# A change to a kernel

A Trainium2 kernel in Tile for eight cores. Each change is traced through the code before it is run; then its result is given, and at the end why.

## The inputs

From the reference program:

~~~python
D_MODEL = 2048
BATCH = 1
SEQ = 1024
DEPTH = 1
CHUNK = 64
EPS = 1e-6
S5_WIDTH = D_MODEL // 2
S5_GROUP = 16
S5_GROUPS = S5_WIDTH // S5_GROUP
S5_STATE = 64
S5_DT_MIN = 1e-3
S5_DT_MAX = 1e-1
RET_HEADS = 8
RET_WIDTH = D_MODEL // 2
RET_V_HEAD = RET_WIDTH // RET_HEADS
RET_QK_HEAD = RET_V_HEAD // 2
RET_QK = RET_HEADS * RET_QK_HEAD
ROPE_BASE = 10000.0
COL_SIZES = (S5_WIDTH, S5_WIDTH, RET_QK, RET_QK, RET_WIDTH, RET_WIDTH, D_MODEL, D_MODEL)
IN_COLS = 2 * S5_WIDTH + 2 * RET_QK + 2 * RET_WIDTH + 2 * D_MODEL
SPLIT_IDX = (S5_WIDTH,
             2 * S5_WIDTH,
             2 * S5_WIDTH + RET_QK,
             2 * S5_WIDTH + 2 * RET_QK,
             2 * S5_WIDTH + 2 * RET_QK + RET_WIDTH,
             2 * S5_WIDTH + 2 * RET_QK + 2 * RET_WIDTH,
             2 * S5_WIDTH + 2 * RET_QK + 2 * RET_WIDTH + D_MODEL)
kernel_name = "hybrid_s5_retention_gated_block"
_drawn_inputs = setup_float32
def setup_float32(seed: int = 0) -> dict:
    key = jax.random.key(0)
    ks = jax.random.split(key, 20)
    f32 = jnp.float32
    nrm = lambda k, s: jax.random.normal(k, s, f32)
    x = nrm(ks[0], (BATCH, SEQ, D_MODEL))
    norm_pre = 1.0 + 0.01 * nrm(ks[1], (DEPTH, D_MODEL))
    w_in = nrm(ks[2], (DEPTH, D_MODEL, IN_COLS)) * D_MODEL ** -0.5
    lam_re = -0.5 + 0.01 * nrm(ks[3], (DEPTH, S5_GROUPS, S5_STATE))
    lam_im = (math.pi * jnp.arange(S5_STATE, dtype=f32))[None, None, :] + 0.01 * nrm(ks[4], (DEPTH, S5_GROUPS, S5_STATE))
    log_step = jax.random.uniform(ks[5], (DEPTH, S5_GROUPS), f32, math.log(S5_DT_MIN), math.log(S5_DT_MAX))
    s5_b_re = nrm(ks[6], (DEPTH, S5_GROUPS, S5_STATE, S5_GROUP)) * (2 * S5_GROUP) ** -0.5
    s5_b_im = nrm(ks[7], (DEPTH, S5_GROUPS, S5_STATE, S5_GROUP)) * (2 * S5_GROUP) ** -0.5
    s5_c_re = nrm(ks[8], (DEPTH, S5_GROUPS, S5_GROUP, S5_STATE)) * (2 * S5_STATE) ** -0.5
    s5_c_im = nrm(ks[9], (DEPTH, S5_GROUPS, S5_GROUP, S5_STATE)) * (2 * S5_STATE) ** -0.5
    s5_d = nrm(ks[10], (DEPTH, S5_WIDTH))
    w_glu = nrm(ks[11], (DEPTH, S5_WIDTH, S5_WIDTH)) * S5_WIDTH ** -0.5
    b_glu = 0.01 * nrm(ks[12], (DEPTH, S5_WIDTH))
    w_proj_s5 = nrm(ks[13], (DEPTH, S5_WIDTH, D_MODEL)) * S5_WIDTH ** -0.5
    w_proj_ret = nrm(ks[14], (DEPTH, RET_WIDTH, D_MODEL)) * RET_WIDTH ** -0.5
    w_out = nrm(ks[15], (DEPTH, D_MODEL, D_MODEL)) * D_MODEL ** -0.5
    norm_post = 1.0 + 0.01 * nrm(ks[16], (DEPTH, D_MODEL))
    return {"x": x, "norm_pre": norm_pre, "w_in": w_in, "lam_re": lam_re, "lam_im": lam_im,
            "log_step": log_step, "s5_b_re": s5_b_re, "s5_b_im": s5_b_im, "s5_c_re": s5_c_re,
            "s5_c_im": s5_c_im, "s5_d": s5_d, "w_glu": w_glu, "b_glu": b_glu,
            "w_proj_s5": w_proj_s5, "w_proj_ret": w_proj_ret, "w_out": w_out, "norm_post": norm_post}
def setup_float32(seed=0):
    import zlib
    import numpy as np
    out = dict(_drawn_inputs(seed))
    spreads = {}
    factors = {'norm_pre': 10.707,
     'lam_re': 64.0,
     'lam_im': 17.397,
     'log_step': 18.164,
     's5_b_re': 34.561,
     's5_b_im': 33.483,
     's5_c_re': 34.828,
     's5_c_im': 35.524,
     'b_glu': 28.37,
     'norm_post': 46.858}
    for name, (base, spread) in spreads.items():
        noise = np.random.default_rng([zlib.crc32(name.encode()), seed]).standard_normal(out[name].shape)
        drawn = base * np.exp(spread * noise) if base else spread * noise
        out[name] = __import__('jax').numpy.asarray(drawn.astype(out[name].dtype))
    for name, factor in factors.items():
        out[name] = (out[name] * factor).astype(out[name].dtype)
    return out
def setup_inputs():
    return {k: jnp.asarray(v).astype(jnp.bfloat16) for k, v in setup_float32(0).items()}
~~~

## The kernel

This version passes the check below.

~~~python
import math
import numpy as np
import ml_dtypes
import concourse.bass as bass
from concourse import mybir
BF = mybir.dt.bfloat16
F32 = mybir.dt.float32
AF = mybir.ActivationFunctionType
OP = mybir.AluOpType
AX = mybir.AxisListType
G8 = [list(range(8))]
CORES = ("core_a", "core_b", "hbm")
EPS = 1e-6
MAGIC = 12582912.0
TWO_PI = 2.0 * math.pi
C1 = 6.28125
C2 = float(np.float32(TWO_PI - 6.28125))
C3 = float(TWO_PI - 6.28125 - C2)
INV2PI = 1.0 / TWO_PI
KV = list(range(9)) + list(range(7, -1, -1))
NK = len(KV)
def input_shard_spec():
    return {
        "lam_re": (None, CORES, None),
        "lam_im": (None, CORES, None),
        "log_step": (None, CORES),
        "s5_b_re": (None, CORES, None, None),
        "s5_b_im": (None, CORES, None, None),
        "s5_c_re": (None, CORES, None, None),
        "s5_c_im": (None, CORES, None, None),
        "s5_d": (None, CORES),
        "w_glu": (None, None, CORES),
        "b_glu": (None, CORES),
        "w_proj_s5": (None, None, CORES),
        "w_proj_ret": (None, None, CORES),
        "w_out": (None, None, CORES),
        "norm_post": (None, CORES),
    }
def _consts():
    p = np.arange(128)
    cb = np.zeros((128, 2432), np.float32)
    cb[:, 0:128] = np.eye(128)
    perm = np.zeros((128, 128))
    for base in (0, 64):
        for d in range(32):
            perm[base + d + 32, base + d] = -1.0
            perm[base + d, base + d + 32] = 1.0
    cb[:, 128:256] = perm
    cb[:, 256:384] = 1.0 / 128.0
    inv = 10000.0 ** (-np.arange(0, 64, 2, dtype=np.float64) / 64)
    ang = inv[(p % 32)][:, None] * np.arange(1024)[None, :]
    sc = np.where(p < 64, 1.0, 0.125)[:, None]
    cb[:, 384:1408] = np.cos(ang) * sc
    cb[:, 1408:2432] = np.sin(ang) * sc
    g = np.log1p(-np.exp2(-5.0 - np.arange(8)))
    i = np.arange(128)
    hb = np.zeros((8, 128, 256), np.float32)
    same = (i[:, None] // 64) == (i[None, :] // 64)
    dist = np.abs(i[:, None] - i[None, :])
    keep = same | (i[:, None] < i[None, :])
    for h in range(8):
        hb[h, :, 0:128] = np.where(keep, np.exp(dist * g[h]), 0.0)
        hb[h, :, 128:256] = np.exp((i + 1.0) * g[h])[None, :]
    hf = np.zeros((8, 128, 2), np.float32)
    for h in range(8):
        hf[h, :, 0] = np.exp((127.0 - i) * g[h])
        hf[h, :, 1] = np.exp(128.0 * g[h])
    cf = np.zeros((128, 4 + NK + 128), np.float32)
    cf[:, 0] = np.where(p < 64, math.pi / 2, 0.0)
    cf[:, 1] = np.where(p < 64, 0.0, -math.pi / 2)
    cf[:, 2] = np.where(p < 64, 1.0, -1.0)
    cf[:, 3] = EPS
    cf[:, 4:4 + NK] = np.array(KV)[None, :]
    cf[:, 4 + NK:] = np.arange(128)[None, :]
    bf = ml_dtypes.bfloat16
    return cb.astype(bf), hb.astype(bf), hf, cf
def kernel(tc, ins, outs):
    nc = tc.nc
    out = outs[0]
    cb_np, hb_np, hf_np, cf_np = _consts()
    cb_d = nc.inline_tensor(cb_np, name="cst_common")
    hb_d = nc.inline_tensor(hb_np, name="cst_head_b")
    hf_d = nc.inline_tensor(hf_np, name="cst_head_f")
    cf_d = nc.inline_tensor(cf_np, name="cst_f")
    sy, sc, ve, gp, te = nc.sync, nc.scalar, nc.vector, nc.gpsimd, nc.tensor
    with tc.sbuf_pool(name="sb", bufs=1) as sb, tc.psum_pool(name="ps", bufs=8) as pp:
        cnt = [0]
        TAGS = dict(
            w4=(5, "w_u w_qk w_v w_zs w_zr w_glu w_ps w_pr w_o0 w_o1"),
            w8=(4, "w_gs w_gr g_all0 g_all1 m_all0 m_all1"),
            hT=(4, "hT0 hT1 hT2 hT3 m_all2 m_all3 fa_c fa_d"),
            s4=(7, "bb x_my h_my hT_my ta tb argc kc ct_t st_t vv vt wv ort st trig x_res fa0 fa1 fa2 fa3"),
            s2=(8, "kth kzz kph kphr ktmp snk mt junk2 bba uT qk u2 gT zs_s zr_s qs_ k0 qx pm stb osq gsig kzt cw sw"),
            s1=(3, "c_s m0 m1 m2 m3 m4"),
            s1b=(4, "gm f0 f1 f2 f3 f4 ft jk"),
            pz=(5, "qj p_w pj_w kt zr yr ys"),
        )
        tag_of = {n: (t, b) for t, (b, ns) in TAGS.items() for n in ns.split()}
        def S(shape, dt, name):
            cnt[0] += 1
            if name in tag_of:
                t, b = tag_of[name]
                return sb.tile(shape, dt, name="%s_%d" % (name, cnt[0]), tag=t, bufs=b)
            return sb.tile(shape, dt, name=name)
        def bank(dt=F32):
            cnt[0] += 1
            return pp.tile([128, 512] if dt == F32 else [128, 1024], dt, name="b%d" % cnt[0], tag="bank")
        def after(inst, prev):
            tc.add_manual_dep(inst.ins, prev.ins.name, mybir.DependencyInfo(mybir.DependencyClass.Sync, mybir.DependencyReason.DATA), reason="load order")
            return inst
        with tc.manual_schedule(engines={mybir.EngineType.PE, mybir.EngineType.Activation, mybir.EngineType.DVE, mybir.EngineType.SP, mybir.EngineType.Pool}):
            pid = sy.partition_id()
            x_my = S([128, 2048], BF, "x_my")
            for n in range(2):
                sy.dma_start(out=x_my[:, n * 1024:(n + 1) * 1024], in_=ins["x"][0, bass.ds(pid * 128, 128), n * 1024:(n + 1) * 1024])
            warm = S([128, 2], F32, "warm")
            ve.memset(warm[:], 1.0)
            sc.activation(out=warm[:, 1:2], in_=warm[:, 0:1], func=AF.Sqrt)
            cb = S([128, 384], BF, "cb")
            sy.dma_start(out=cb[:], in_=cb_d[:, 0:384])
            ident, perm, ones = cb[:, 0:128], cb[:, 128:256], cb[:, 256:384]
            npre = S([16, 128], BF, "npre")
            sy.dma_start(out=npre[:], in_=ins["norm_pre"][0].rearrange("(k p) -> k p", p=128))
            cf = S([128, 4 + NK + 128], F32, "cf")
            sy.dma_start(out=cf[:], in_=cf_d[:])
            lamn = S([8, 4, 64], BF, "lamn")
            lsb = S([128, 8], BF, "lsb")
            sc.dma_start(out=lamn[:, 0, :], in_=ins["lam_re"][0])
            sc.dma_start(out=lamn[:, 2, :], in_=ins["lam_im"][0])
            sc.dma_start(out=lsb[:], in_=ins["log_step"][0:1, :].broadcast_to([128, 8]))
            cn = S([128, 4, 64], BF, "cn")
            sc.dma_start(out=cn[:, 0, :], in_=ins["s5_c_re"][0].rearrange("g h p -> (g h) p"))
            sc.dma_start(out=cn[:, 2, :], in_=ins["s5_c_im"][0].rearrange("g h p -> (g h) p"))
            w = ins["w_in"][0].rearrange("(k p) c -> p k c", p=128)
            w_u = S([128, 16, 128], BF, "w_u")
            w_qk = S([128, 16, 128], BF, "w_qk")
            w_v = S([128, 16, 128], BF, "w_v")
            def load_a(k0_, k1_, dep=None):
                ks = slice(k0_, k1_)
                for t, c, off, width in ((w_u, 0, 0, 128), (w_qk, 0, 2048, 64), (w_qk, 64, 2560, 64), (w_v, 0, 3072, 128)):
                    d = sy.dma_start(out=t[:, ks, c:c + width], in_=w[:, ks, bass.ds(pid * width + off, width)])
                    if dep is not None:
                        after(d, dep)
            load_a(0, 4)
            load_a(4, 8)
            bre = S([128, 8, 16], BF, "bre")
            bim = S([128, 8, 16], BF, "bim")
            for t, nm in ((bre, "s5_b_re"), (bim, "s5_b_im")):
                for hf_ in (0, 64):
                    sy.dma_start(out=t[hf_:hf_ + 64], in_=ins[nm][0].rearrange("g p h -> p g h"))
            def wcols(name, off, width, dep=None):
                t = S([128, 16, width], BF, name)
                d = sy.dma_start(out=t[:], in_=w[:, :, bass.ds(pid * width + off, width)])
                if dep is not None:
                    after(d, dep)
                return t
            eps = cf[:, 3:4]
            junk2 = S([128, 1024], BF, "junk2")
            junk = S([128, 1024], BF, "junk2")
            ssq = S([128, 4], F32, "ssq")
            for n in range(2):
                c0 = n * 1024
                sc.activation(out=junk[:, n * 512:(n + 1) * 512], in_=x_my[:, c0:c0 + 512], func=AF.Square, accum_out=ssq[:, n:n + 1])
                ve.scalar_tensor_tensor(out=junk2[:, n * 512:(n + 1) * 512], in0=x_my[:, c0 + 512:c0 + 1024], scalar=1.0, in1=x_my[:, c0 + 512:c0 + 1024],
                                        op0=OP.mult, op1=OP.mult, accum_out=ssq[:, 2 + n:3 + n])
            npT = bank(BF)
            te.transpose(out=npT[:, 0:16], in_=npre[:], identity=ident[0:16, 0:16])
            rst = S([128, 3], F32, "rst")
            ve.tensor_reduce(out=rst[:, 0:1], in_=ssq[:], axis=AX.X, op=OP.add)
            gpre = S([128, 16], F32, "gpre")
            ve.tensor_copy(out=gpre[:], in_=npT[:, 0:16])
            sc.activation(out=rst[:, 1:2], in_=rst[:, 0:1], func=AF.Sqrt, bias=eps, scale=1.0 / 2048)
            ve.reciprocal(out=rst[:, 2:3], in_=rst[:, 1:2])
            h_my = S([128, 2048], BF, "h_my")
            hT_my = S([128, 16, 128], BF, "hT_my")
            hTq = [S([128, 4, 1024], BF, "hT%d" % q) for q in range(4)]
            hk = lambda k: hTq[k // 4][:, k % 4, :]
            g_all = [S([128, 8, 512], BF, "g_all%d" % n) for n in range(2)]
            yr_all = [S([128, 8, 512], BF, "yr_all%d" % n) for n in range(2)]
            ys_all = [S([128, 8, 512], BF, "ys_all%d" % n) for n in range(2)]
            PIECES = ((0, 2), (2, 4), (4, 8), (8, 12), (12, 16))
            NP = len(PIECES)
            def scale_h(eng, c0, c1):
                if eng is sc:
                    sc.activation(out=h_my[:, c0:c1], in_=x_my[:, c0:c1], func=AF.Copy, scale=rst[:, 2:3])
                else:
                    ve.tensor_scalar(out=h_my[:, c0:c1], in0=x_my[:, c0:c1], scalar1=rst[:, 2:3], scalar2=None, op0=OP.mult)
            scale_h(ve, 0, 512)
            scale_h(sc, 1024, 1536)
            scale_h(ve, 512, 1024)
            scale_h(sc, 1536, 2048)
            cc_cm = tc.collective(replica_groups=G8, shared_outs=[t[:] for t in hTq + g_all + yr_all + ys_all], sems=NP + 7)
            cc = cc_cm.__enter__()
            evac = []
            tb_ = []
            for (k0_, k1_) in PIECES:
                nk = k1_ - k0_
                pb = bank(BF)
                for k in range(k0_, k1_):
                    te.transpose(out=pb[:, (k - k0_) * 128:(k - k0_ + 1) * 128], in_=h_my[:, k * 128:(k + 1) * 128], identity=ident)
                evac.append(ve.tensor_tensor(out=hT_my[:, k0_:k1_, :],
                                             in0=pb[:, 0:nk * 128].rearrange("p (k t) -> p k t", t=128),
                                             in1=gpre[:, k0_:k1_].unsqueeze(2).broadcast_to([128, nk, 128]), op=OP.mult))
                inc = 0
                for k in range(k0_, k1_):
                    inc += cc.remote_dma_broadcast_einops(
                        hk(k).rearrange("p (r t) -> p r t", r=8), hT_my[:, k, :],
                        remote_sem=cc.sems[len(evac) - 1], repeat="R p f -> S p R f",
                        local_sem=cc.sems[NP + 6])
                tb_.append(inc)
            for i, (k0_, k1_) in enumerate(PIECES):
                cc.wait_inc(cc.sems[i], tb_[i], acquire=[hTq[k0_ // 4][:, k0_ % 4:(k0_ % 4) + k1_ - k0_, :]])
            load_a(8, 12, evac[4])
            load_a(12, 16, evac[4])
            def gather(slot, dst, src):
                i = cc.remote_dma_broadcast_einops(dst, src, remote_sem=cc.sems[NP + slot], repeat="R p f -> S p R f")
                cc.wait_inc(cc.sems[NP + slot], i, acquire=[dst])
            w_zs = wcols("w_zs", 1024, 128, evac[4])
            dsk = S([16, 128], BF, "dsk")
            sy.dma_start(out=dsk[:], in_=ins["s5_d"][0:1, :].broadcast_to([16, 128]))
            bgl = S([128, 1], BF, "bgl")
            sy.dma_start(out=bgl[:], in_=ins["b_glu"][0].rearrange("(p o) -> p o", o=1))
            hb = S([128, 256], BF, "hb")
            hf = S([128, 2], F32, "hf")
            sy.dma_start(out=hb[:], in_=hb_d[bass.ds(pid, 1)].rearrange("o p c -> (o p) c"))
            sy.dma_start(out=hf[:], in_=hf_d[bass.ds(pid, 1)].rearrange("o p c -> (o p) c"))
            dmask, xi = hb[:, 0:128], hb[:, 128:256]
            zeta, g128 = hf[:, 0:1], hf[:, 1:2]
            trig = S([128, 2048], BF, "trig")
            sy.dma_start(out=trig[:], in_=cb_d[:, 384:2432])
            cos_t, sin_t = trig[:, 0:1024], trig[:, 1024:2048]
            w_zr = wcols("w_zr", 4096, 128)
            w_gs = wcols("w_gs", 5120, 256)
            w_gr = wcols("w_gr", 7168, 256)
            kt = S([128, 8, 128], BF, "kt")
            gp.memset(kt[:], 0.0)
            ub = [bank(), bank()]
            qb = [bank(), bank()]
            vb = [bank(), bank()]
            def group_a(k):
                for j in range(8):
                    te.matmul(ub[j // 4][:, (j % 4) * 128:(j % 4 + 1) * 128],
                              lhsT=hk(k).rearrange("p (c j) -> p c j", j=8)[:, :, j], rhs=w_u[:, k, :],
                              start=(k == 0 and j % 4 == 0), stop=(k == 15), skip_group_check=True)
                for n in range(2):
                    te.matmul(qb[n][:], lhsT=w_qk[:, k, :], rhs=hk(k)[:, n * 512:(n + 1) * 512], start=(k == 0), stop=(k == 15))
                for t in range(8):
                    te.matmul(vb[t // 4][:, (t % 4) * 128:(t % 4 + 1) * 128],
                              lhsT=hk(k)[:, t * 128:(t + 1) * 128], rhs=w_v[:, k, :],
                              start=(k == 0 and t % 4 == 0), stop=(k == 15), skip_group_check=True)
            ve.tensor_copy(out=lamn[:].rearrange("g (a b) p -> g a b p", b=2)[:, :, 1, :], in_=lamn[:].rearrange("g (a b) p -> g a b p", b=2)[:, :, 0, :])
            ve.tensor_copy(out=cn[:].rearrange("g (a b) p -> g a b p", b=2)[:, :, 1, :], in_=cn[:].rearrange("g (a b) p -> g a b p", b=2)[:, :, 0, :])
            lamT = bank(BF)
            te.transpose(out=lamT[:, 0:8], in_=lamn[:, 0:2, :].rearrange("g i p -> g (i p)"), identity=ident[0:8, 0:8])
            te.transpose(out=lamT[:, 8:16], in_=lamn[:, 2:4, :].rearrange("g i p -> g (i p)"), identity=ident[0:8, 0:8])
            cT = bank(BF)
            te.transpose(out=cT[:, 0:128], in_=cn[:, 0:2, :].rearrange("g i p -> g (i p)"), identity=ident)
            te.transpose(out=cT[:, 128:256], in_=cn[:, 2:4, :].rearrange("g i p -> g (i p)"), identity=ident)
            for k in range(16):
                group_a(k)
            c_s = S([128, 2, 8, 16], F32, "c_s")
            ve.tensor_scalar(out=c_s[:].rearrange("p a g h -> p (a g h)"), in0=cT[:, 0:256], scalar1=cf[:, 2:3], scalar2=None, op0=OP.mult)
            lam = S([128, 16], F32, "lam")
            ve.tensor_copy(out=lam[:], in_=lamT[:, 0:16])
            lr, li = lam[:, 0:8], lam[:, 8:16]
            sm = S([128, 24, 8], F32, "sm")
            smn = [0]
            def small():
                smn[0] += 1
                return sm[:, smn[0] - 1, :]
            step, z, th = small(), small(), small()
            sc.activation(out=step, in_=lsb[:], func=AF.Exp)
            ve.tensor_tensor(out=z, in0=lr, in1=step, op=OP.mult)
            ang = small()
            ve.tensor_tensor(out=ang, in0=li, in1=step, op=OP.mult)
            def reduce_angle(dst, src, tmp, terms, eng=ve):
                eng.tensor_scalar(out=tmp, in0=src, scalar1=INV2PI, scalar2=MAGIC, op0=OP.mult, op1=OP.add)
                ve.tensor_scalar(out=tmp, in0=tmp, scalar1=-MAGIC, scalar2=None, op0=OP.add)
                cur = src
                for c in terms:
                    ve.scalar_tensor_tensor(out=dst, in0=tmp, scalar=-c, in1=cur, op0=OP.mult, op1=OP.add)
                    cur = dst
                ve.tensor_scalar(out=dst, in0=dst, scalar1=3.1415925, scalar2=-3.1415925, op0=OP.min, op1=OP.max)
            reduce_angle(th, ang, small(), (C1, C2, C3))
            th8 = small()
            t8s = small()
            ve.tensor_scalar(out=t8s, in0=th, scalar1=8.0, scalar2=None, op0=OP.mult)
            reduce_angle(th8, t8s, small(), (C1, C2))
            argc = S([128, 1024], F32, "argc")
            kc = S([128, 1024], F32, "kc")
            ct_t = S([128, 8, 128], F32, "ct_t")
            st_t = S([128, 8, 128], F32, "st_t")
            gp.tensor_tensor(out=argc[:].rearrange("p (g c) -> p g c", g=8), in0=th8.unsqueeze(2).broadcast_to([128, 8, 128]),
                             in1=cf[:, 4 + NK:].unsqueeze(1).broadcast_to([128, 8, 128]), op=OP.mult)
            gp.tensor_scalar(out=kc[:], in0=argc[:], scalar1=INV2PI, scalar2=MAGIC, op0=OP.mult, op1=OP.add)
            gp.tensor_scalar(out=kc[:], in0=kc[:], scalar1=-MAGIC, scalar2=-TWO_PI, op0=OP.add, op1=OP.mult)
            gp.tensor_tensor(out=argc[:], in0=argc[:], in1=kc[:], op=OP.add)
            f3 = lambda t: t[:].rearrange("p g c -> p (g c)")
            kv = cf[:, 4:4 + NK]
            kvb = kv.unsqueeze(1).broadcast_to([128, 8, NK])
            kth = S([128, 8, NK], F32, "kth")
            kz = S([128, 8, NK], F32, "kzz")
            ve.tensor_tensor(out=kth[:], in0=th.unsqueeze(2).broadcast_to([128, 8, NK]), in1=kvb, op=OP.mult)
            ve.tensor_tensor(out=kz[:], in0=z.unsqueeze(2).broadcast_to([128, 8, NK]), in1=kvb, op=OP.mult)
            kph = S([128, 2, 8, NK], F32, "kph")
            for a in range(2):
                ve.tensor_scalar(out=kph[:, a], in0=kth[:], scalar1=cf[:, a:a + 1], scalar2=None, op0=OP.add)
            kphr = S([128, 2, 8, NK], F32, "kphr")
            ktmp = S([128, 2, 8, NK], F32, "ktmp")
            fl = lambda t: t[:].rearrange("p a g k -> p (a g k)")
            reduce_angle(fl(kphr), fl(kph), fl(ktmp), (C1, C2))
            tn = small()
            sc.activation(out=tn, in_=z, func=AF.Tanh, scale=0.5)
            mag = S([128, 8, NK], F32, "mag")
            sc.activation(out=mag[:], in_=kz[:], func=AF.Exp)
            sn, sh, s2 = small(), small(), small()
            sc.activation(out=sn, in_=th, func=AF.Sin)
            sc.activation(out=sh, in_=th, func=AF.Sin, scale=0.5)
            snk = S([128, 2, 8, NK], F32, "snk")
            sc.activation(out=snk[:], in_=kphr[:], func=AF.Sin)
            r8 = mag[:, :, 8]
            sc.activation(out=f3(st_t), in_=argc[:], func=AF.Sin, scale=1.0 - 1e-5)
            sc.activation(out=kc[:], in_=argc[:], func=AF.Sin, scale=0.5)
            e_t = S([128, 2, 8, NK], F32, "e_t")
            ve.tensor_tensor(out=e_t[:], in0=snk[:], in1=mag[:].unsqueeze(1).broadcast_to([128, 2, 8, NK]), op=OP.mult)
            E1, E2 = e_t[:, 0], e_t[:, 1]
            em, om = small(), small()
            ve.tensor_scalar(out=om, in0=tn, scalar1=-1.0, scalar2=1.0, op0=OP.mult, op1=OP.add)
            ve.reciprocal(out=om, in_=om)
            ve.scalar_tensor_tensor(out=em, in0=tn, scalar=2.0, in1=om, op0=OP.mult, op1=OP.mult)
            mg = small()
            ve.tensor_scalar(out=mg, in0=em, scalar1=1.0, scalar2=None, op0=OP.add)
            ve.tensor_tensor(out=s2, in0=sh, in1=sh, op=OP.mult)
            nr, ni, t0, t1 = small(), small(), small(), small()
            ve.tensor_tensor(out=t0, in0=s2, in1=mg, op=OP.mult)
            ve.scalar_tensor_tensor(out=nr, in0=t0, scalar=-2.0, in1=em, op0=OP.mult, op1=OP.add)
            ve.tensor_tensor(out=ni, in0=sn, in1=mg, op=OP.mult)
            den = small()
            ve.tensor_tensor(out=t0, in0=lr, in1=lr, op=OP.mult)
            ve.tensor_tensor(out=t1, in0=li, in1=li, op=OP.mult)
            ve.tensor_tensor(out=den, in0=t0, in1=t1, op=OP.add)
            ve.reciprocal(out=den, in_=den)
            fr, fi, t2, t3 = small(), small(), small(), small()
            ve.tensor_tensor(out=t0, in0=nr, in1=lr, op=OP.mult)
            ve.tensor_tensor(out=t1, in0=ni, in1=li, op=OP.mult)
            ve.tensor_tensor(out=t0, in0=t0, in1=t1, op=OP.add)
            ve.tensor_tensor(out=fr, in0=t0, in1=den, op=OP.mult)
            ve.tensor_tensor(out=t2, in0=ni, in1=lr, op=OP.mult)
            ve.tensor_tensor(out=t3, in0=nr, in1=li, op=OP.mult)
            ve.tensor_tensor(out=t2, in0=t2, in1=t3, op=OP.subtract)
            ve.tensor_tensor(out=fi, in0=t2, in1=den, op=OP.mult)
            frb = fr.unsqueeze(2).broadcast_to([128, 8, 16])
            fib = fi.unsqueeze(2).broadcast_to([128, 8, 16])
            bb = S([128, 6, 8, 16], F32, "bb")
            ve.tensor_tensor(out=bb[:, 0], in0=bre[:], in1=frb, op=OP.mult)
            ve.tensor_tensor(out=bb[:, 1], in0=bim[:], in1=fib, op=OP.mult)
            ve.tensor_tensor(out=bb[:, 2], in0=bim[:], in1=frb, op=OP.mult)
            ve.tensor_tensor(out=bb[:, 3], in0=bre[:], in1=fib, op=OP.mult)
            ve.tensor_tensor(out=bb[:, 4], in0=bb[:, 0], in1=bb[:, 1], op=OP.subtract)
            ve.tensor_tensor(out=bb[:, 5], in0=bb[:, 2], in1=bb[:, 3], op=OP.add)
            bbr, bbi = bb[:, 4], bb[:, 5]
            bbs = S([128, 8, 16], BF, "bbs")
            ve.tensor_copy(out=bbs[0:64], in_=bbr[0:64])
            ve.tensor_copy(out=bbs[64:128], in_=bbi[64:128])
            def outer(dst, a0, e0, a1, e1, ks, nk, op):
                ta = S([128, 8, nk, 16], F32, "ta")
                tb = S([128, 8, nk, 16], F32, "tb")
                sh4 = [128, 8, nk, 16]
                ve.tensor_tensor(out=ta[:], in0=a0.unsqueeze(2).broadcast_to(sh4), in1=e0[:, :, ks:ks + nk].unsqueeze(3).broadcast_to(sh4), op=OP.mult)
                gp.tensor_tensor(out=tb[:], in0=a1.unsqueeze(2).broadcast_to(sh4), in1=e1[:, :, ks:ks + nk].unsqueeze(3).broadcast_to(sh4), op=OP.mult)
                f4 = lambda t: t[:].rearrange("p g k h -> p (g k h)")
                if op == "sub":
                    ve.tensor_tensor(out=f4(dst), in0=f4(ta), in1=f4(tb), op=OP.subtract)
                else:
                    ve.scalar_tensor_tensor(out=f4(dst), in0=f4(ta), scalar=-1.0, in1=f4(tb), op0=OP.mult, op1=OP.subtract)
            bba = S([128, 8, 8, 16], BF, "bba")
            outer(bba, bbr, E1, bbi, E2, 9, 8, "sub")
            ve.tensor_tensor(out=kc[:], in0=kc[:], in1=kc[:], op=OP.mult)
            ve.tensor_scalar(out=f3(ct_t), in0=kc[:], scalar1=-2.0, scalar2=1.0, op0=OP.mult, op1=OP.add)
            cab = S([128, 8, 9, 16], BF, "cab")
            outer(cab, c_s[:, 0], E1, c_s[:, 1], E2, 0, 9, "sub")
            qj = S([128, 8, 8, 16], BF, "qj")
            outer(qj, c_s[:, 0], E2, c_s[:, 1], E1, 1, 8, "negadd")
            def evac_a():
                uT = S([128, 8, 8, 16], BF, "uT")
                for n in range(2):
                    sc.copy(out=uT[:, :, n * 4:(n + 1) * 4, :].rearrange("p g j h -> p j g h"),
                            in_=ub[n][:].rearrange("p (j g h) -> p j g h", j=4, g=8))
                qk = S([128, 1024], BF, "qk")
                v_sb = S([128, 8, 128], BF, "v_sb")
                for n in range(2):
                    ve.tensor_copy(out=qk[:, n * 512:(n + 1) * 512], in_=qb[n][:])
                    sc.copy(out=v_sb[:, n * 4:(n + 1) * 4, :].rearrange("p t e -> p (t e)"), in_=vb[n][:])
                return uT, qk, v_sb
            uT, qk, v_sb = evac_a()
            def proj_unit(wt, c0, n):
                b = bank()
                for k in range(16):
                    te.matmul(b[:], lhsT=wt[:, k, c0:c0 + 128], rhs=hk(k)[:, n * 512:(n + 1) * 512], start=(k == 0), stop=(k == 15))
                return b
            zs = S([128, 1024], BF, "zs")
            zr = S([128, 1024], BF, "zr")
            zsg = S([128, 1024], BF, "zs_s")
            zrg = S([128, 1024], BF, "zr_s")
            def silu_unit(wt, t, sg_, n):
                b = proj_unit(wt, 0, n)
                r = slice(n * 512, (n + 1) * 512)
                sc.activation(out=sg_[:, r], in_=b[:], func=AF.Sigmoid)
                ve.tensor_tensor(out=t[:, r], in0=b[:], in1=sg_[:, r], op=OP.mult)
            sg = S([128, 2, 2, 1024], BF, "sg")
            def gate_unit(M, a, n):
                b = proj_unit((w_gs, w_gr)[a], M * 128, n)
                sc.activation(out=sg[:, M, a, n * 512:(n + 1) * 512], in_=b[:], func=AF.Sigmoid)
            silu_unit(w_zs, zs, zsg, 0)
            pTb = bank(BF)
            for g in range(8):
                te.transpose(out=pTb[:, g * 128:(g + 1) * 128], in_=bba[:, g].rearrange("p k h -> p (k h)"), identity=ident)
            u2 = S([128, 8, 128], BF, "u2")
            u2b = bank(BF)
            for g in range(8):
                te.transpose(out=u2b[:, g * 128:(g + 1) * 128], in_=uT[:, g].rearrange("p j h -> p (j h)"), identity=ident)
            mbs = [bank(), bank()]
            for g in range(8):
                te.matmul(mbs[g // 4][0:16, (g % 4) * 128:(g % 4 + 1) * 128], lhsT=bbs[:, g], rhs=cab[:, g, 0:8, :].rearrange("p k h -> p (k h)"),
                          start=True, stop=True, skip_group_check=True)
            rbs = [bank(), bank()]
            for n in range(2):
                te.matmul(rbs[n][:], lhsT=perm, rhs=qk[:, n * 512:(n + 1) * 512], start=True, stop=True)
            p_w = S([128, 8, 2, 64], BF, "p_w")
            pj_w = S([128, 8, 2, 64], BF, "pj_w")
            pT4 = pTb[:].rearrange("p (g a s) -> p g a s", g=8, a=2)
            sc.copy(out=u2[:].rearrange("p g c -> p (g c)"), in_=u2b[:])
            ve.tensor_copy(out=p_w[:], in_=pT4)
            ve.tensor_copy(out=pj_w[:, :, 0, :], in_=pT4[:, :, 1, :])
            ve.tensor_scalar(out=pj_w[:, :, 1, :], in0=pT4[:, :, 0, :], scalar1=-1.0, scalar2=None, op0=OP.mult)
            mt = S([16, 8, 128], BF, "mt")
            ddiag = S([16, 8, 16], F32, "ddiag")
            gp.tensor_tensor(out=ddiag[:], in0=dsk[:].rearrange("p (g h) -> p g h", g=8), in1=ident[0:16, 0:16].unsqueeze(1).broadcast_to([16, 8, 16]), op=OP.mult)
            for hlf in range(2):
                mv = mbs[hlf][0:16, :].rearrange("p (g k) -> p g k", g=4)
                ve.tensor_tensor(out=mt[:, hlf * 4:hlf * 4 + 4, 0:16], in0=mv[:, :, 0:16], in1=ddiag[:, hlf * 4:hlf * 4 + 4, :], op=OP.add)
                sc.copy(out=mt[:, hlf * 4:hlf * 4 + 4, 16:128], in_=mv[:, :, 16:128])
            for s in range(8):
                sy.dma_start(out=kt[s * 16:(s + 1) * 16, :, s * 16:128], in_=mt[:, :, 0:128 - 16 * s])
            qkr = S([128, 1024], BF, "qkr")
            qs = S([128, 1024], BF, "qs_")
            k0 = S([64, 1024], BF, "k0")
            gp.tensor_tensor(out=qs[:], in0=qk[:], in1=cos_t, op=OP.mult)
            for n in range(2):
                r = slice(n * 512, (n + 1) * 512)
                ve.tensor_tensor(out=qkr[:, r], in0=rbs[n][:], in1=sin_t[:, r], op=OP.mult)
                ve.tensor_tensor(out=qkr[:, r], in0=qkr[:, r], in1=qs[:, r], op=OP.add)
            sy.dma_start(out=k0[:], in_=qkr[64:128, :])
            qx = S([64, 8, 128], BF, "qx")
            gp.tensor_tensor(out=qx[:], in0=qkr[0:64, :].rearrange("p (t i) -> p t i", t=8), in1=xi[0:64].unsqueeze(1).broadcast_to([64, 8, 128]), op=OP.mult)
            silu_unit(w_zs, zs, zsg, 1)
            vv = S([128, 8, 128], F32, "vv")
            vt = S([128, 8, 128], F32, "vt")
            wv = S([128, 8, 128], F32, "wv")
            for hlf in range(2):
                s_b, sj_b = bank(), bank()
                for g4 in range(4):
                    g = hlf * 4 + g4
                    te.matmul(s_b[:, g4 * 128:(g4 + 1) * 128], lhsT=p_w[:, g].rearrange("p a s -> p (a s)"), rhs=u2[:, g, :], start=True, stop=True, skip_group_check=True)
                    te.matmul(sj_b[:, g4 * 128:(g4 + 1) * 128], lhsT=pj_w[:, g].rearrange("p a s -> p (a s)"), rhs=u2[:, g, :], start=True, stop=True, skip_group_check=True)
                gs = slice(hlf * 4, hlf * 4 + 4)
                ff = lambda t: t[:, gs].rearrange("p g c -> p (g c)")
                ve.tensor_tensor(out=ff(vv), in0=s_b[:], in1=ff(ct_t), op=OP.mult)
                ve.tensor_tensor(out=ff(vt), in0=sj_b[:], in1=ff(st_t), op=OP.mult)
                gp.tensor_tensor(out=ff(vv), in0=ff(vv), in1=ff(vt), op=OP.add)
            kzb = bank(BF)
            for t in range(7):
                te.transpose(out=kzb[:, t * 64:(t + 1) * 64], in_=qkr[64:128, t * 128:(t + 1) * 128], identity=ident[64:128, 64:128])
            kzt = S([128, 7, 64], BF, "kzt")
            sc.mul(out=kzt[:].rearrange("p t d -> p (t d)"), in_=kzb[:, 0:448], mul=zeta)
            silu_unit_b = proj_unit(w_zr, 0, 0)
            sc.activation(out=zrg[:, 0:512], in_=silu_unit_b[:], func=AF.Sigmoid)
            for g in range(4):
                ve.tensor_tensor_scan(out=wv[:, g, :], data0=r8[:, g:g + 1].broadcast_to([128, 128]), data1=vv[:, g, :], initial=0.0, op0=OP.mult, op1=OP.add)
            cw = S([128, 8, 128], BF, "cw")
            sw = S([128, 8, 128], BF, "sw")
            gp.memset(cw[:, :, 0:1], 0.0)
            gp.memset(sw[:, :, 0:1], 0.0)
            gp.tensor_tensor(out=sw[:, 0:4, 1:128], in0=wv[:, 0:4, 0:127], in1=st_t[:, 0:4, 0:127], op=OP.mult)
            for g in range(4, 8):
                ve.tensor_tensor_scan(out=wv[:, g, :], data0=r8[:, g:g + 1].broadcast_to([128, 128]), data1=vv[:, g, :], initial=0.0, op0=OP.mult, op1=OP.add)
            gp.tensor_tensor(out=sw[:, 4:8, 1:128], in0=wv[:, 4:8, 0:127], in1=st_t[:, 4:8, 0:127], op=OP.mult)
            for q in (0, 4):
                ve.tensor_tensor(out=cw[:, q:q + 4, 1:128], in0=wv[:, q:q + 4, 0:127], in1=ct_t[:, q:q + 4, 0:127], op=OP.mult)
            ve.tensor_tensor(out=zr[:, 0:512], in0=silu_unit_b[:], in1=zrg[:, 0:512], op=OP.mult)
            pm = S([128, 8, 128], BF, "pm")
            for n in range(2):
                sb_ = bank()
                for t4 in range(4):
                    t = n * 4 + t4
                    te.matmul(sb_[:, t4 * 128:(t4 + 1) * 128], lhsT=k0[:, t * 128:(t + 1) * 128], rhs=qkr[0:64, t * 128:(t + 1) * 128], start=True, stop=True, skip_group_check=True)
                ve.tensor_tensor(out=pm[:, n * 4:n * 4 + 4, :], in0=sb_[:].rearrange("p (t i) -> p t i", t=4), in1=dmask.unsqueeze(1).broadcast_to([128, 4, 128]), op=OP.mult)
            st = S([64, 8, 128], F32, "st")
            stb = S([64, 8, 128], BF, "stb")
            for n in range(2):
                kb = bank()
                for t4 in range(4 if n == 0 else 3):
                    t = n * 4 + t4
                    te.matmul(kb[0:64, t4 * 128:(t4 + 1) * 128], lhsT=kzt[:, t, :], rhs=v_sb[:, t, :], start=True, stop=True, skip_group_check=True)
                for t4 in range(4 if n == 0 else 3):
                    t = n * 4 + t4
                    kvt = kb[0:64, t4 * 128:(t4 + 1) * 128]
                    if t == 0:
                        ve.tensor_copy(out=st[:, 1, :], in_=kvt)
                    else:
                        ve.scalar_tensor_tensor(out=st[:, t + 1, :], in0=st[:, t, :], scalar=g128[0:64], in1=kvt, op0=OP.mult, op1=OP.add)
            gp.tensor_copy(out=stb[:, 1:8, :], in_=st[:, 1:8, :])
            silu_unit(w_zr, zr, zrg, 1)
            gT = S([128, 8, 8, 16], BF, "gT")
            for hlf in range(2):
                yb = bank()
                for g4 in range(4):
                    g = hlf * 4 + g4
                    o = yb[:, g4 * 128:(g4 + 1) * 128]
                    te.matmul(o, lhsT=u2[:, g, :], rhs=kt[:, g, :], start=(g4 == 0), stop=False, skip_group_check=True)
                    te.matmul(o, lhsT=cw[:, g, :], rhs=cab[:, g, 1:9, :].rearrange("p k h -> p (k h)"), start=False, stop=False, skip_group_check=True)
                    te.matmul(o, lhsT=sw[:, g, :], rhs=qj[:, g].rearrange("p k h -> p (k h)"), start=False, stop=(g4 == 3), skip_group_check=True)
                sc.activation(out=gT[:, :, hlf * 4:hlf * 4 + 4, :].rearrange("p t g h -> p g t h"),
                              in_=yb[:].rearrange("p (g t h) -> p g t h", g=4, t=8), func=AF.Gelu_apprx_tanh)
            yr = S([128, 1024], BF, "yr")
            osq = S([128, 1024], BF, "osq")
            ort = S([128, 1024], F32, "ort")
            obs = []
            for n in range(2):
                ob = bank()
                for t4 in range(4):
                    t = n * 4 + t4
                    o = ob[:, t4 * 128:(t4 + 1) * 128]
                    te.matmul(o, lhsT=v_sb[:, t, :], rhs=pm[:, t, :], start=(t4 == 0), stop=(t == 0), skip_group_check=True)
                    if t:
                        te.matmul(o, lhsT=stb[:, t, :], rhs=qx[:, t, :], start=False, stop=True, skip_group_check=True)
                obs.append(ob)
            gb = bank(BF)
            gate_b = proj_unit(w_gs, 0, 0)
            for t in range(8):
                te.transpose(out=gb[:, t * 128:(t + 1) * 128], in_=gT[:, t].rearrange("p g h -> p (g h)"), identity=ident)
            cc.wait_inc(cc.sems[NP + 6], 16 * gp.remote_dma_broadcast_local_sem_inc, acquire_for_writing=[hT_my[:]], block_collective=True)
            g_my = S([128, 1024], BF, "g_my")
            for n in range(2):
                ve.tensor_copy(out=g_my[:, n * 512:(n + 1) * 512].rearrange("p (c t) -> p t c", t=8),
                               in_=gb[:].rearrange("p (t c) -> p t c", t=8)[:, :, n * 64:(n + 1) * 64])
                gather(n, g_all[n][:], g_my[:, n * 512:(n + 1) * 512])
            for n in range(2):
                sc.activation(out=osq[:, n * 512:(n + 1) * 512], in_=obs[n][:], func=AF.Square)
            mbs = [bank(), bank()]
            for n in range(2):
                r = slice(n * 512, (n + 1) * 512)
                te.matmul(mbs[n][:], lhsT=ones, rhs=osq[:, r], start=True, stop=True)
                sc.activation(out=ort[:, r], in_=mbs[n][:], func=AF.Sqrt, bias=eps)
                ve.reciprocal(out=ort[:, r], in_=ort[:, r])
                ve.tensor_tensor(out=ort[:, r], in0=ort[:, r], in1=zr[:, r], op=OP.mult)
                ve.tensor_tensor(out=yr[:, r], in0=obs[n][:], in1=ort[:, r], op=OP.mult)
                gather(2 + n, yr_all[n][:], yr[:, r])
            bglf = S([128, 1], F32, "bglf")
            gp.tensor_copy(out=bglf[:], in_=bgl[:])
            gp.tensor_tensor(out=zs[:], in0=zs[:], in1=g_my[:], op=OP.mult)
            sc.activation(out=sg[:, 0, 0, 0:512], in_=gate_b[:], func=AF.Sigmoid)
            w_glu = S([128, 8, 128], BF, "w_glu")
            sy.dma_start(out=w_glu[:], in_=ins["w_glu"][0].rearrange("(k p) c -> p k c", p=128))
            w_ps = S([128, 8, 256], BF, "w_ps")
            sy.dma_start(out=w_ps[:], in_=ins["w_proj_s5"][0].rearrange("(k p) c -> p k c", p=128))
            w_pr = S([128, 8, 256], BF, "w_pr")
            sy.dma_start(out=w_pr[:], in_=ins["w_proj_ret"][0].rearrange("(k p) c -> p k c", p=128))
            x_res = S([128, 8, 256], BF, "x_res")
            sy.dma_start(out=x_res[:], in_=ins["x"][0].rearrange("(t p) c -> p t c", p=128)[:, :, bass.ds(pid * 256, 256)])
            gpost = S([128, 256], BF, "gpost")
            sy.dma_start(out=gpost[:], in_=ins["norm_post"][0:1, :].broadcast_to([128, 256]))
            w_o = []
            for i in range(2):
                w_o.append(S([128, 8, 256], BF, "w_o%d" % i))
                sy.dma_start(out=w_o[i][:], in_=ins["w_out"][0].rearrange("(k p) c -> p k c", p=128)[:, i * 8:(i + 1) * 8, :])
            gate_unit(1, 0, 0)
            gate_unit(0, 1, 0)
            gsig = S([128, 1024], BF, "gsig")
            ys = S([128, 1024], BF, "ys")
            for n in range(2):
                r = slice(n * 512, (n + 1) * 512)
                lb = bank()
                for k in range(8):
                    te.matmul(lb[:], lhsT=w_glu[:, k, :], rhs=g_all[n][:, k, :], start=(k == 0), stop=(k == 7))
                sc.activation(out=gsig[:, r], in_=lb[:], func=AF.Sigmoid, bias=bglf[:])
                ve.tensor_tensor(out=ys[:, r], in0=gsig[:, r], in1=zs[:, r], op=OP.mult)
                gather(4 + n, ys_all[n][:], ys[:, r])
            gate_unit(1, 1, 0)
            cc_cm.__exit__(None, None, None)
            BLK = ((0, 256), (256, 256), (512, 256), (768, 128), (896, 128))
            NB = len(BLK)
            ssa = [S([128, 8, n_ // 128], F32, "ssa%d" % b) for b, (_, n_) in enumerate(BLK)]
            def open_back(m_, f_, blks):
                nt = sum(BLK[b][1] for b in blks) // 128
                cm = tc.collective(replica_groups=G8, shared_outs=[t[:] for t in m_ + f_] + [ssa[b][:] for b in blks], sems=2 * len(blks) + nt)
                c = cm.__enter__()
                sems = iter(c.sems)
                return cm, c, sems
            def gather2(dst, src, acq):
                s_ = next(cc_s)
                i = cc.remote_dma_broadcast_einops(dst, src, remote_sem=s_, repeat="R p f -> S p R f")
                cc.wait_inc(s_, i, acquire=[acq])
            def proj(b):
                t0_, TB = BLK[b]
                h_, q0 = t0_ // 512, t0_ % 512
                m = S([128, 2, TB], BF, "m%d" % b)
                for M in range(2):
                    mb = bank()
                    for a, (wt, y) in enumerate(((w_pr, yr_all), (w_ps, ys_all))):
                        for k in range(8):
                            te.matmul(mb[:, a * TB:(a + 1) * TB], lhsT=wt[:, k, M * 128:(M + 1) * 128], rhs=y[h_][:, k, q0:q0 + TB],
                                      start=(k == 0 and a == 0), stop=(k == 7), skip_group_check=True)
                    gm = S([128, 2, TB], BF, "gm")
                    for a in range(2):
                        ve.tensor_tensor(out=gm[:, a], in0=mb[:, a * TB:(a + 1) * TB], in1=sg[:, M, 1 - a, t0_:t0_ + TB], op=OP.mult)
                    ve.tensor_tensor(out=m[:, M, :], in0=gm[:, 0], in1=gm[:, 1], op=OP.add)
                gather2(m_all[b].rearrange("p r m t -> p r (m t)"), m[:].rearrange("p m t -> p (m t)"), m_all[b])
            def final(b):
                t0_, TB = BLK[b]
                NT = TB // 128
                ob = bank()
                ss = S([128, NT], F32, "ss%d" % b)
                for t in range(NT):
                    for k in range(16):
                        te.matmul(ob[:, t * 256:(t + 1) * 256], lhsT=m_all[b][:, k // 2, k % 2, t * 128:(t + 1) * 128], rhs=w_o[k // 8][:, k % 8, :],
                                  start=(k == 0 and t == 0), stop=(k == 15), skip_group_check=True)
                    jk = S([128, 256], BF, "jk")
                    sc.activation(out=jk[:], in_=ob[:, t * 256:(t + 1) * 256], func=AF.Square, accum_out=ss[:, t:t + 1])
                gather2(ssa[b][:], ss[:], ssa[b][:])
                return ob
            def finish(b, ob):
                t0_, TB = BLK[b]
                NT = TB // 128
                rs = S([128, 3, NT], F32, "rs%d" % b)
                ve.tensor_reduce(out=rs[:, 0, :], in_=ssa[b][:].rearrange("p r t -> p t r"), axis=AX.X, op=OP.add)
                sc.activation(out=rs[:, 1, :], in_=rs[:, 0, :], func=AF.Sqrt, bias=eps, scale=1.0 / 2048)
                ve.reciprocal(out=rs[:, 2, :], in_=rs[:, 1, :])
                for t in range(NT):
                    tt = t0_ // 128 + t
                    f = S([128, 256], BF, "f%d" % b)
                    ft = S([128, 256], F32, "ft")
                    ve.scalar_tensor_tensor(out=ft[:], in0=ob[:, t * 256:(t + 1) * 256], scalar=rs[:, 2, t:t + 1], in1=gpost[:], op0=OP.mult, op1=OP.mult)
                    ve.tensor_tensor(out=f[:], in0=ft[:], in1=x_res[:, tt, :], op=OP.add)
                    gather2(fa[tt], f[:], fa[tt])
                    sy.dma_start(out=out[0, tt * 128:(tt + 1) * 128, :].rearrange("p (r c) -> p r c", r=8), in_=fa[tt])
            m01 = [S([128, 8, 2, 256], BF, "m_all%d" % b) for b in range(2)]
            f01 = [S([128, 8, 256], BF, "fa%d" % b) for b in range(4)]
            cc_cm, cc, cc_s = open_back(m01, f01, (0, 1))
            m_all = [t[:] for t in m01]
            fa = [t[:] for t in f01]
            proj(0)
            proj(1)
            gate_unit(0, 0, 1)
            o0 = final(0)
            gate_unit(0, 1, 1)
            o1 = final(1)
            finish(0, o0)
            gate_unit(1, 0, 1)
            finish(1, o1)
            gate_unit(1, 1, 1)
            cc_cm.__exit__(None, None, None)
            m2 = S([128, 8, 2, 256], BF, "m_all2")
            m3 = S([128, 2, 8, 2, 128], BF, "m_all3")
            f2 = [S([128, 2, 8, 256], BF, "fa_%s" % i) for i in "cd"]
            cc_cm, cc, cc_s = open_back([m2, m3], f2, (2, 3, 4))
            m_all += [m2[:], m3[:, 0], m3[:, 1]]
            fa += [f2[i // 2][:, i % 2] for i in range(4)]
            proj(2)
            proj(3)
            proj(4)
            o2 = final(2)
            o3 = final(3)
            finish(2, o2)
            o4 = final(4)
            finish(3, o3)
            finish(4, o4)
            cc_cm.__exit__(None, None, None)
~~~

## The check

Each version is built for the chip and then run in the instruction-level simulator with its race detector on. The run must end, and the outputs must be finite and agree with the reference within bounds. A version can fail by a data race, a semaphore race, a deadlock, NaN or inf, wrong values, a read of memory that it has not written, or a refusal by the build. The simulator fills memory that was never written with NaN and refuses most reads of bytes that still belong to an earlier tile. Tile gives a tile its slot at its first write; tiles of one tag take their slots in the order in which the code first writes them, while other ready work may be reordered; a deadlock over slots is found when the kernel is built.

## Change 1, to the kernel above

~~~diff
--- before.py
+++ after.py
@@ -3,6 +3,8 @@
 import ml_dtypes
 import concourse.bass as bass
 from concourse import mybir
+from concourse.libnrt import CoreAddress, get_dma_mask_from_physical
+from concourse.replica_groups import logical_to_physical_core_id
 BF = mybir.dt.bfloat16
 F32 = mybir.dt.float32
 AF = mybir.ActivationFunctionType
@@ -593,10 +595,26 @@
             ssa = [S([128, 8, n_ // 128], F32, "ssa%d" % b) for b, (_, n_) in enumerate(BLK)]
             def open_back(m_, f_, blks):
                 nt = sum(BLK[b][1] for b in blks) // 128
-                cm = tc.collective(replica_groups=G8, shared_outs=[t[:] for t in m_ + f_] + [ssa[b][:] for b in blks], sems=2 * len(blks) + nt)
+                cm = tc.collective(replica_groups=G8, shared_outs=[t[:] for t in m_ + f_] + [ssa[b][:] for b in blks], sems=3 * len(blks))
                 c = cm.__enter__()
                 sems = iter(c.sems)
                 return cm, c, sems
+            def route(src_logical, dst_logical, node):
+                sp = logical_to_physical_core_id(src_logical, node)
+                dp = logical_to_physical_core_id(dst_logical, node)
+                ca = CoreAddress.from_physical(dp)
+                return ca.pnc, ca.rid, get_dma_mask_from_physical(sp, dp)
+            def to_root(pairs):
+                s_ = next(cc_s)
+                for arm in tc.SwitchCoreId([mybir.EngineType.Pool], n=128):
+                    r = arm.logical % 8
+                    root = arm.logical - r
+                    pnc, rid, mask = route(arm.logical, root, arm.node_id_4)
+                    for dst, src in pairs:
+                        cc.remote_dma(dst[:, r, :], src, remote_sem=s_, pid=pnc, routing_id=rid, dma_engine_mask=mask)
+                    if r == 0:
+                        total = sum(bin(route(root + q, root, arm.node_id_4)[2]).count("1") for q in range(8))
+                        cc.wait_inc(s_, total * len(pairs), acquire=[d for d, _ in pairs])
             def gather2(dst, src, acq):
                 s_ = next(cc_s)
                 i = cc.remote_dma_broadcast_einops(dst, src, remote_sem=s_, repeat="R p f -> S p R f")
@@ -636,13 +654,17 @@
                 ve.tensor_reduce(out=rs[:, 0, :], in_=ssa[b][:].rearrange("p r t -> p t r"), axis=AX.X, op=OP.add)
                 sc.activation(out=rs[:, 1, :], in_=rs[:, 0, :], func=AF.Sqrt, bias=eps, scale=1.0 / 2048)
                 ve.reciprocal(out=rs[:, 2, :], in_=rs[:, 1, :])
+                pairs = []
                 for t in range(NT):
                     tt = t0_ // 128 + t
                     f = S([128, 256], BF, "f%d" % b)
                     ft = S([128, 256], F32, "ft")
                     ve.scalar_tensor_tensor(out=ft[:], in0=ob[:, t * 256:(t + 1) * 256], scalar=rs[:, 2, t:t + 1], in1=gpost[:], op0=OP.mult, op1=OP.mult)
                     ve.tensor_tensor(out=f[:], in0=ft[:], in1=x_res[:, tt, :], op=OP.add)
-                    gather2(fa[tt], f[:], fa[tt])
+                    pairs.append((fa[tt], f[:]))
+                to_root(pairs)
+                for t in range(NT):
+                    tt = t0_ // 128 + t
                     sy.dma_start(out=out[0, tt * 128:(tt + 1) * 128, :].rearrange("p (r c) -> p r c", r=8), in_=fa[tt])
             m01 = [S([128, 8, 2, 256], BF, "m_all%d" % b) for b in range(2)]
             f01 = [S([128, 8, 256], BF, "fa%d" % b) for b in range(4)]
~~~

### Trace

1. The hunks in the diff's order:
 - Imports: adds `CoreAddress`, `get_dma_mask_from_physical` and `logical_to_physical_core_id`.
 - `open_back`: the semaphore count goes from `2 * len(blks) + nt` to `3 * len(blks)`.
 - New `route` and `to_root`: remote writes into `dst[:, r, :]`, one semaphore per call, and a wait inside a per-core arm on Pool.
 - `finish`: `gather2(fa[tt], ...)` per tile becomes one `to_root(pairs)` per block, followed by a second loop with the output DMA. It touches `fa*` (tags `s4`, `hT`), `f%d` and `ft` (tag `s1b`), and `out`.

2. Names. `route` uses `CoreAddress.from_physical(dp)`, `ca.pnc`, `ca.rid` and the mask helper, all imported. Their behaviour is in no printed line, so nothing rests on them. `cc` and `cc_s` are read when `to_root` is called, after `cc_cm, cc, cc_s = open_back(...)`, so each call uses the collective then open.

3. Semaphore supply. Does `3 * len(blks)` cover every `next(cc_s)`? In the first collective the blocks are (0, 1), giving 6. `proj` takes one each (2), `final` one each (2), `finish` one each through `to_root` (2), so 6 are used. In the second, the blocks (2, 3, 4) give 9, and 3 + 3 + 3 are taken. The old count was 2·2 + 4 = 8 and 2·3 + 4 = 10, one per tile for the last gather. The iterator never runs dry.

4. Slots of tag `s1b` (4 buffers). Pairs now hold `f` across a whole block. In block 0, NT = 2, and the first writes run ft, f0, ft, f0, which is four tiles. The `ft` tiles end at their add, and the `f0` tiles end at the sends, which need no later tile of the tag. For block 1 the same four follow. Blocks 3 and 4 have NT = 1. The sends come before any later first write that would need those slots, so no cycle arises here.

5. Shapes. `fa[tt]` is `[128, 8, 256]`, so `dst[:, r, :]` is `[128, 256]`, which matches `f[:]`. For `f2[i // 2][:, i % 2]` the view is again `[128, 8, 256]`. The eight sources r = 0..7 hit disjoint columns of the root's tile, so they do not overlap.

6. The wait count at the root. `total` sums the set bits of the masks for sources root+0..root+7, times `len(pairs)`: two pairs in block 0, one in block 3. The code counts one increment for each engine in a mask. The Trainium skill's page on DMA says each participating engine posts a strongly ordered +1 that lands after its data; how `remote_dma` counts on its remote semaphore is not printed. The sum covers all eight senders, the root included, so a matching count would mean that every slice has landed. This is left unsettled and no fault is charged to it.

7. Which cores receive data? The loop visits `arm.logical`, sets `r = arm.logical % 8` and `root = arm.logical - r`. For logical 0: r = 0, root = 0, it sends to itself and waits. For logical 3: r = 3, root = 0, it sends its slice to core 0 and does not wait. For logical 7: r = 7, root = 0, the same. Every `cc.remote_dma` has the root as its destination. In the removed code, `remote_dma_broadcast_einops(dst, src, ..., repeat="R p f -> S p R f")` sent each core's slice to all eight, and `cc.wait_inc(s_, i, acquire=[acq])` ran on all eight. So on cores 1..7 both the writer of `fa` and the wait on its arrival are gone.

8. Do cores 1..7 still read `fa`? The second loop of `finish` holds `sy.dma_start(out=out[0, tt * 128:(tt + 1) * 128, :]..., in_=fa[tt])`. It stands outside the `for arm in tc.SwitchCoreId(...)` and outside `if r == 0`. It is an SP DMA that every core issues. Traced on core 3, block 0, t = 0: `ft` and `f` are computed, `f` goes to core 0 at column block 3, nothing is written to core 3's own `fa[0]`, then SP reads the whole of `fa[0]`, 8 × 256 columns. Not even column block 3 of the local tile is filled, since `dst` is addressed at the root.

9. What lies in that memory on core 3? `fa0` to `fa3` carry tag `s4` with 7 buffers, which was shared by `x_my`, `h_my`, `argc`, `vv`, `wv`, `ort` and the rest. The slots hold bytes of those earlier tiles or of nothing. `fa_c` and `fa_d` carry tag `hT`, earlier filled by `hT0` to `hT3`. No other line writes `fa`: a search of the code finds only `to_root`'s remote writes and the `acquire` in the root's arm. The bytes therefore never become this tile's on cores 1..7.

10. Could the collective itself mark them as owned? `shared_outs=[t[:] for t in m_ + f_]` declares them as targets, but the acquisition at arrival is `acquire=[d for d, _ in pairs]`, which only the root's arm executes. The declaration writes no data. The simulator refuses most reads of bytes that still belong to an earlier tile and fills unwritten memory with NaN, so the read on cores 1..7 is of one kind or the other.

11. Sender side. The non-root arms have no wait of their own on the sends out of `f`. The printed `gather2` also names no local semaphore for `f`, so how the release of the source is ordered is not printed. It stays a possibility and ranks below the certain read. The `ssa` and `m_all` gathers still broadcast to all eight and are unchanged.

12. Weighing. The semaphore supply, slots and shapes hold up. The fault that every schedule meets is the unconditional output DMA on seven cores from `fa` tiles that only the root's copy receives. It is met at the first `finish(0, o0)`. If a check looked only at the root's output and tolerated such reads, the version could survive, but the stated simulator refuses them. The forecast is a read of memory never written under that tile, with non-root outputs wrong or NaN as the lesser variant.

Verdict before the run: it reads memory that it has not written, or goes out of bounds (chance of passing: 20 in 100).

### Result

The version read memory that it had not written, or went out of bounds.

~~~text
concourse.bass_interp.WorkerFailure: Worker process crashed during simulation: 4 (exit code 1), 8 (exit code 1)
Worker 4 raised RuntimeError: Attempt to read data for sbuf tensor fa0_161_1105 (id: 120) accessed memory that's potentially conflicting with
- st_t_61_575 (line 105, id: 52)
(The other workers' errors are in this exception's `raised`, and on stderr.)
~~~

## Trying a fix

Steps 7 to 10 found it: worker 4 reads fa0_161_1105 (id 120), which only the root receives, while its bytes still belong to st_t_61_575 (line 105, id 52). The output DMA must run in the root's arm, beside the acquire; Pool already runs that arm.

~~~diff
--- before.py
+++ after.py
@@ -605,5 +605,5 @@
                 ca = CoreAddress.from_physical(dp)
                 return ca.pnc, ca.rid, get_dma_mask_from_physical(sp, dp)
-            def to_root(pairs):
+            def to_root(pairs, row):
                 s_ = next(cc_s)
                 for arm in tc.SwitchCoreId([mybir.EngineType.Pool], n=128):
@@ -616,4 +616,6 @@
                         total = sum(bin(route(root + q, root, arm.node_id_4)[2]).count("1") for q in range(8))
                         cc.wait_inc(s_, total * len(pairs), acquire=[d for d, _ in pairs])
+                        for j, (d, _) in enumerate(pairs):
+                            gp.dma_start(out=out[0, (row + j) * 128:(row + j + 1) * 128, :].rearrange("p (r c) -> p r c", r=8), in_=d)
             def gather2(dst, src, acq):
                 s_ = next(cc_s)
@@ -663,8 +665,5 @@
                     ve.tensor_tensor(out=f[:], in0=ft[:], in1=x_res[:, tt, :], op=OP.add)
                     pairs.append((fa[tt], f[:]))
-                to_root(pairs)
-                for t in range(NT):
-                    tt = t0_ // 128 + t
-                    sy.dma_start(out=out[0, tt * 128:(tt + 1) * 128, :].rearrange("p (r c) -> p r c", r=8), in_=fa[tt])
+                to_root(pairs, t0_ // 128)
             m01 = [S([128, 8, 2, 256], BF, "m_all%d" % b) for b in range(2)]
             f01 = [S([128, 8, 256], BF, "fa%d" % b) for b in range(4)]
~~~

Only the root now reads `fa`, behind its own arm's count, so the seven invalid reads are gone. Pool on the root waits for each block's arrivals, but every peer's send needs only `ssa` sends already issued, so no cycle forms. The remaining risks are the unsettled increment per mask bit, the ordering of `f` at its sender, and a check that also compares the other cores' now unwritten `out`. They keep the outcome open, though a pass is more likely. Chance of passing: 66 in 100.

The patched version passed the check.

The pass confirms that only the root needs to write `out` for this check, which accepts the other cores' unwritten copies. The patch cures the fault, though it was not run on a chip. It gives up the SP queue for these DMAs: Pool on the root now holds its later sends behind each block's arrivals. The forecast's "seven invalid reads" counts cores; with eight output DMAs from `fa` on each, the code held 56, of which the printed message quotes one.

## Why change 1 failed

An output DMA may read a tile only on a core where something has filled it; the rule that most reads of bytes still belonging to an earlier tile are refused comes from the check's text. Before the change, `gather2(fa[tt], f[:], fa[tt])` pushed every slice to all eight cores, so the same output DMA was sound on each of them. On a chip the failing version would likely leave the root's result alone and put stale bytes in the other cores' `out` (not run).

The trace in hindsight. Step 8 decided it, with step 9.

Step 7 is false in "it sends to itself and waits" and in "the wait on its arrival are gone": the `cc.wait_inc` in this arm holds no engine, and the join pads the other arms to the root's count, so the later DMA still waits for a count on cores 1 to 7, with no data behind it. Step 10 is false in "which only the root's arm executes": the call only declares a count. For the same reason step 1 is false in "a wait inside a per-core arm on Pool", and step 7 in saying that the removed `cc.wait_inc` "ran on all eight": each was a declaration, which holds back later accesses to the acquired buffers.

The counts 6 of 6 and 9 of 9, and 8 and 10 before, recount correctly. The patched version keeps the count of step 6 and the senders of step 11, so the simulator accepts both; neither is shown for a chip.

To carry over. When a gather to all cores becomes a send to one root, check every later read of the receiving tile that still runs on all cores: a declared count there supplies no bytes and does not make the tile written.
